# A change to a kernel

A Trainium2 kernel in Tile. Each change is traced through the code before it is run; then its result is given, and at the end why.

## The inputs

From the reference program:

~~~python
D_MODEL = 1024
BATCH = 1
SEQ = 2048
DEPTH = 2
N_A_LAYERS = DEPTH // 2
N_B_LAYERS = DEPTH - N_A_LAYERS
CHUNK = 128
A_EXPAND = 2
A_WIDTH = A_EXPAND * D_MODEL
A_GROUPS = 16
A_GROUP_DIM = A_WIDTH // A_GROUPS
HEAD_DIM = 64
N_Q_HEADS = D_MODEL // HEAD_DIM
N_KV_HEADS = max(1, N_Q_HEADS // 8)
Q_PER_KV = N_Q_HEADS // N_KV_HEADS
B_WIDTH = N_Q_HEADS * HEAD_DIM
KV_WIDTH = N_KV_HEADS * HEAD_DIM
WINDOW = 128
ROPE_THETA = 10000.0
EPS = 1e-5
kernel_name = "yoco_gmlp_swa_sink_hybrid"
_drawn_inputs = setup_inputs
def setup_inputs(seed: int = 0) -> dict:
    key = jax.random.key(seed)
    ks = jax.random.split(key, 20)
    f32 = jnp.float32
    nrm = lambda k, shp, sc: jax.random.normal(k, shp, f32) * sc
    return {
        "x": nrm(ks[0], (BATCH, SEQ, D_MODEL), 1.0),
        "a_norm_g": 1.0 + nrm(ks[1], (N_A_LAYERS, D_MODEL), 0.02),
        "a_w_in": nrm(ks[2], (N_A_LAYERS, D_MODEL, 3 * A_WIDTH), D_MODEL ** -0.5),
        "a_ln_g": 1.0 + nrm(ks[3], (N_A_LAYERS, A_WIDTH), 0.02),
        "a_ln_b": nrm(ks[4], (N_A_LAYERS, A_WIDTH), 0.02),
        "a_ws": nrm(ks[5], (N_A_LAYERS, A_GROUPS, CHUNK, CHUNK), 0.5 * CHUNK ** -0.5),
        "a_bs": 1.0 + nrm(ks[6], (N_A_LAYERS, A_GROUPS, CHUNK), 0.02),
        "a_w_out": nrm(ks[7], (N_A_LAYERS, A_WIDTH, D_MODEL), 0.5 * A_WIDTH ** -0.5),
        "kv_norm_g": 1.0 + nrm(ks[8], (D_MODEL,), 0.02),
        "w_kv": nrm(ks[9], (D_MODEL, 2 * KV_WIDTH), D_MODEL ** -0.5),
        "b_kv": nrm(ks[10], (2 * KV_WIDTH,), 0.02),
        "b_norm_g": 1.0 + nrm(ks[11], (N_B_LAYERS, D_MODEL), 0.02),
        "b_w_in": nrm(ks[12], (N_B_LAYERS, D_MODEL, 2 * B_WIDTH), D_MODEL ** -0.5),
        "b_bq": nrm(ks[13], (N_B_LAYERS, B_WIDTH), 0.02),
        "b_sinks": nrm(ks[14], (N_B_LAYERS, N_Q_HEADS), 1.0),
        "b_w_out": nrm(ks[15], (N_B_LAYERS, B_WIDTH, D_MODEL), B_WIDTH ** -0.5),
        "final_norm_g": 1.0 + nrm(ks[16], (D_MODEL,), 0.02),
    }
def setup_inputs(seed=0):
    import zlib
    import numpy as np
    out = dict(_drawn_inputs(seed))
    spreads = {}
    factors = {'a_norm_g': 5.861,
     'a_ln_g': 8.0,
     'a_ln_b': 8.0,
     'a_bs': 8.0,
     'kv_norm_g': 8.0,
     'b_kv': 4.956,
     'b_norm_g': 8.0,
     'b_bq': 8.0,
     'b_sinks': 64.0,
     'final_norm_g': 8.179}
    for name, (base, spread) in spreads.items():
        noise = np.random.default_rng([zlib.crc32(name.encode()), seed]).standard_normal(out[name].shape)
        drawn = base * np.exp(spread * noise) if base else spread * noise
        out[name] = __import__('jax').numpy.asarray(drawn.astype(out[name].dtype))
    for name, factor in factors.items():
        out[name] = (out[name] * factor).astype(out[name].dtype)
    return out
~~~

## The kernel

This version passes the check below. Parts that the changes do not touch are left out, as marked.

~~~python
import heapq
from collections import deque
from contextlib import ExitStack
import numpy as np
import concourse.bass as bass
import concourse.tile as tile
from concourse import mybir
from concourse._compat import with_exitstack
from concourse.masks import make_identity
F32 = mybir.dt.float32
F32R = mybir.dt.float32r
I32 = mybir.dt.int32
AF = mybir.ActivationFunctionType
ALU = mybir.AluOpType
P = 128
S = 2048
D = 1024
KD = D // P
TB = 512
NB = S // TB
TT = TB // P
AW = 2048
NJ = AW // P
NQ = 4
HD = 64
RING = 9
EPS = 1e-5
SC = HD ** -0.5
NEG = -3.0e38
TH = 2
# ... lines 31 to 37 stand in the diff
RN1 = 4
RN2 = 5
TAIL1 = 3
TAIL2 = 4
TAIL_POOL = ()
GATE_ENG = 'V'
STEPS = ("11", "12", "s2", "s1", "s3", "s4", "22")
PLAIN = ("11", "12", "21", "22")
PIECES = "k00 k01 q00 q01 g00 q10 q11 g01 q20 q21 g10 q30 q31 g11 g20 g21 g30 g31".split()
PIECES2 = ("k00 k01 q00 q01 g00 g01 q10 q11 g10 g11 o00 o01 o02 o03 o04 q20 q21 g20 g21 q30 q31 g30 g31 "
           "o05 o06 o07").split()
# ... lines 49 to 56 stand in the diff
def trunk(ctx: ExitStack, tc: tile.TileContext, xT, wv, wug, wao, wkv, wqg, wbo, wbn, wsT, bs, gains, lngb,
          bq, bkv, sinks, rot, rotT, masks, out):
    nc = tc.nc
    V, A, G, PE = nc.vector, nc.scalar, nc.gpsimd, nc.tensor
    glob = ctx.enter_context(tc.tile_pool(name="glob", bufs=1))
    xcg = ctx.enter_context(tc.tile_pool(name="xcg", bufs=1))
    sm = ctx.enter_context(tc.tile_pool(name="sm", bufs=6))
    psum = ctx.enter_context(tc.tile_pool(name="psum", bufs=8, space=bass.MemoryType.PSUM))
    dram = ctx.enter_context(tc.tile_pool(name="dram", bufs=1, space=bass.MemoryType.DRAM))
    hD = [[dram.tile([P, TB], F32, name=f"h{b}_{k}", tag=f"h{b}_{k}") for k in range(KD)] for b in range(NB)]
    rD = [dram.tile([P, TB], F32, name=f"r{b}", tag=f"r{b}") for b in range(NB)]
    pD = [[dram.tile([P, TB], F32, name=f"p{b}_{k}", tag=f"p{b}_{k}") for k in range(KD)] for b in range(NB)]
    rxD = [dram.tile([P, TB], F32, name=f"rx{b}", tag=f"rx{b}") for b in range(NB)]
    vD = [[dram.tile([P, 2 * TT, 512], F32, name=f"v{i}_{c}", tag=f"v{i}_{c}") for c in range(4)] for i in range(2)]
    wscD = [dram.tile([P, 4, 2, P], F32, name=f"wsc{q}", tag=f"wsc{q}") for q in range(4)]
# ... lines 72 to 79 stand in the diff
        nc.sync.dma_start(dst, src)
    def slot(dt=F32):
        return gen[0].tile([P, TB], dt, name="s", tag="s")
    def bank():
        return psum.tile([P, 512], F32, name="ps", tag="ps")
    ident = glob.tile([P, P], F32, name="ident")
    make_identity(nc, ident)
    ident_r = glob.tile([P, P], F32R, name="ident_r")
    V.tensor_copy(ident_r, ident)
# ... lines 89 to 99 left out
    A.activation(warm, neghalf, AF.Square)
# ... lines 101 to 103 left out
    def split(hi, lo, src, lo_eng=None):
        A.copy(hi, src)
        (lo_eng or V).tensor_tensor(lo, src, hi.bitcast(F32), ALU.subtract)
    def mm3(ps, ah, al, bh, bl, first, last):
        PE.matmul(ps, ah, bh, start=first, stop=False)
        PE.matmul(ps, ah, bl, start=False, stop=False)
        PE.matmul(ps, al, bh, start=False, stop=last)
    def mm3c(ps, ah, al, bh, bl, first):
        PE.matmul(ps, ah, bh, start=first, stop=False, skip_group_check=True)
        PE.matmul(ps, ah, bl, start=False, stop=False, skip_group_check=True)
        PE.matmul(ps, al, bh, start=False, stop=True, skip_group_check=True)
    now = [0]
    events = []
    def at(when, fn):
        heapq.heappush(events, (when, len(seq), fn))
        seq.append(0)
    seq = []
    def after(n, fn):
        at(now[0] + n, fn)
# ... lines 123 to 126 left out
    order = []
    for i in range(2):
        if i == 0:
            order += [wv[c // 2, 2 * (c % 2) + k // 4, k % 4] for c in range(4) for _ in range(2) for k in range(KD)]
        else:
            order += [wv[g, PLAIN.index(n), k] if n in PLAIN else sumD[2 * g + k // 2][int(n[1]) - 1][:, k % 2, :]
                      for g in range(2) for n in STEPS for k in range(4)]
        order += [(n, wug, j) for j0 in (0, 1, 2, 3, 8, 9, 10, 11) for n in STEPS for j in (j0, j0 + 4)]
        order += [(n, wao, j) for j0 in (0, 2, 4, 6) for n in STEPS for j in (j0, j0 + 1)]
    for b in range(NB):
# ... lines 137 to 143 stand in the diff
                order += wqgD[2 * i:2 * i + 2]
            elif kind == "g":
                order.append(wqgD[8 + 2 * i + j])
    order += [wbo[i] for i in range(8)]
    ready = deque()
    wraw = [None]
    pos = [0]
    wtag = [0]
    def fetch():
        if pos[0] >= len(order):
            return
        src = order[pos[0]]
        pos[0] += 1
        if isinstance(src, tuple) or src.shape[-1] == 512:
            ready.append(fetch_a(src))
            return
        w = xcg.tile([P, 2048], F32R, name="w", tag=("s2h", "s2l", "s1h", "s1l")[wtag[0] % 4])
        wtag[0] += 1
        wh, wl = w[:, :1024], w[:, 1024:]
        if src.shape[-1] == 2048:
            G.dma_start(w, src)
        else:
            for z in range(2):
                zs = slice(z * 512, (z + 1) * 512)
                raw = slot()
                load(raw, src[:, zs])
                split(wh[:, zs], wl[:, zs], raw)
        ready.append((wh, wl))
    units = {}
    def fetch_a(src):
        def rd(src):
            t = wraw[0].tile([P, 512], F32, name="w_raw", bufs=RAW_A)
            load(t, src)
# ... lines 177 to 190 left out
        if n == "12":
            u["12"] = rd(q[1])
            w = split_a(u["12"])
            G.tensor_tensor(u["22"], u["21"], u["22"], ALU.add)
            G.tensor_tensor(u["21"], u["11"], u["21"], ALU.subtract)
            G.tensor_tensor(u["11"], u["22"], u["11"], ALU.subtract)
            G.tensor_tensor(u["12"], u["12"], u["11"], ALU.subtract)
# ... lines 198 to 204 left out
    def weights():
        while len(ready) < LOOKAHEAD:
            if pos[0] >= len(order):
# ... lines 208 to 210 left out
    def sumsq_step(acc, src, eng=G):
        sq = slot()
        A.activation(sq, src, AF.Square)
        if acc is None:
            return sq
        eng.tensor_tensor(acc, acc, sq, ALU.add)
        return acc
    def by_token(mean, n):
        dg = slot()[:, :n * P].rearrange("p (c t) -> p c t", c=n)
        idb = ident[:, None, :].broadcast_to([P, n, P])
        V.tensor_tensor(dg, mean.rearrange("p (c t) -> p c t", c=n), idb, ALU.mult)
        m4 = sm.tile([P, n], F32, name="m4")
        V.tensor_reduce(m4, dg, mybir.AxisListType.X, ALU.add)
        V.tensor_scalar(m4, m4, EPS, None, ALU.add)
        r4 = sm.tile([P, n], F32, name="r4")
        G.tensor_tensor(r4, m4, neghalf.broadcast_to([P, n]), ALU.pow)
        return r4, dg, idb
    def rnorm(acc, done, wait=RN1, wait2=RN2, on_r4=None):
        ah, al = slot(F32R), slot(F32R)
        split(ah, al, acc, G)
        def first():
# ... lines 232 to 234 left out
            r4, _, idb = by_token(ps, TT)
# ... lines 236 to 254 left out
            after(wait2, second)
        after(wait, first)
    def proj(xh, xl):
        wh, wl = weights()
        ps = bank()
# ... lines 260 to 266 left out
    def hn_steps(b, hh, hl):
        box = []
# ... lines 269 to 288 left out
    with ExitStack() as actx:
# ... lines 290 to 298 left out
        def new_set(n):
            pool = xca if n in ("s3", "s4", "22") else xcg
            X[n] = [pool.tile([P, 4 * TB], F32R, name="x" + z, tag=n + z) for z in "hl"]
        def load_set(key, n):
            tiles = []
            for k in range(4):
                t = slot()
                load(t, setD[key][n][:, k])
                tiles.append(t)
            def second():
                new_set(n)
                for k in range(4):
                    ks = slice(k * TB, (k + 1) * TB)
                    split(X[n][0][:, ks], X[n][1][:, ks], tiles[k])
            after(1, second)
        def combos(q11, q12, q21, q22, key, k):
            put = lambda n, t: G.dma_start(setD[key][n][:, k], t)
            put("11", q11)
            put("12", q21)
            put("s4", q22)
            yield
            t1, t2 = slot(), slot()
            G.tensor_tensor(t1, q12, q11, ALU.subtract)
            put("s1", t1)
            G.tensor_tensor(t2, q22, t1, ALU.subtract)
            put("s2", t2)
            yield
            t3, t4 = slot(), slot()
            G.tensor_tensor(t3, q22, q12, ALU.subtract)
            put("s3", t3)
            G.tensor_tensor(t4, q21, t2, ALU.subtract)
            put("22", t4)
            yield
        def load_consts(q):
            w, c = slot(), slot()
            w3 = w.rearrange("p (j t) -> p j t", j=4)
            load(w3, wsT[:, 4 * q:4 * q + 4, :])
            load(c, bs[q * 512:(q + 1) * 512].partition_broadcast(P))
            def first():
                G.affine_select(out=w3, in_=w3, pattern=[[0, 4], [1, P]], base=0, channel_multiplier=-1,
                                compare_op=ALU.is_ge, fill=0.0)
            def second():
                ps = bank()
                PE.matmul(ps, ones, w, start=True, stop=True)
                for i in range(4):
                    ts, j = slice(i * P, (i + 1) * P), 4 * q + i
                    V.scalar_tensor_tensor(c[:, ts], ps[:, ts], ln_b[:, j:j + 1], c[:, ts], ALU.mult, ALU.add)
                for i, z in enumerate((w, c)):
                    G.dma_start(wscD[q][:, :, i, :], z.rearrange("p (j t) -> p j t", j=4))
            after(2, first)
            after(5, second)
        def stat_steps(b):
            acc = [None]
            tiles = {}
            def fetch_x(k):
                tiles[k] = slot()
                load(tiles[k], xT[b, k])
            def step(k):
                acc[0] = sumsq_step(acc[0], tiles.pop(k), V)
                if k == KD - 1:
                    rnorm(acc[0], lambda r: G.dma_start(rxD[b], r))
            return [lambda k=k: (k < KD and fetch_x(k), k > 1 and step(k - 2)) for k in range(KD + 2)]
        def x_steps(sb, k, tag):
            qs, its = [], []
            def begin():
                if sb == 0:
                    t = xcg.tile([P, 2048], F32, name="xq", tag=tag)
                    qs.extend(t[:, i * TB:(i + 1) * TB] for i in range(4))
                else:
                    qs.extend(slot() for _ in range(4))
                if sb:
                    for i, z in enumerate(qs):
                        load(z, xT[2 + i // 2, k + 4 * (i % 2)])
                    rs.extend(slot() for _ in range(2))
                    for h in range(2):
                        load(rs[h], rxD[2 + h])
                else:
                    rs.extend(r0[h] for h in range(2))
            rs = []
            def norm(i):
                h, n = i // 2, k + 4 * (i % 2)
                if sb:
# ... lines 381 to 387 stand in the diff
                norm(2 * h + 1)
            def step():
                if not its:
# ... lines 391 to 420 stand in the diff
            z = i % 2
# ... lines 422 to 430 stand in the diff
                def fourth():
                    for i, t in enumerate((hi.bitcast(F32), w)):
                        G.dma_start(dst[:, i * 1024 + z * 512:i * 1024 + (z + 1) * 512], t)
                after(1, fourth)
            after(6, third)
        def chain_of(width, product, keep, done, on_step):
            a = [bank() for _ in range(width)]
            product(a, "11", True)
            p1 = keep(a, 11)
            on_step(0)
            c = [bank() for _ in range(width)]
            product(c, "12", True)
            done(11, c, p1)
# ... lines 444 to 447 left out
            c = [bank() for _ in range(width)]
# ... lines 449 to 452 left out
            done(22, a, p5)
            on_step(4)
            product(c, "s4", False)
            done(12, c, u2)
            on_step(5)
            product(a, "22", False)
            done(21, a, None)
            on_step(6)
        def copies(banks, quarter):
            out = []
            for ps in banks:
                t = slot()
                A.copy(t, ps)
                out.append(t)
            return out
        def by_columns(banks, n, first):
            xh, xl = X[n]
            for ps in banks:
                wh, wl = weights()
                for k in range(4):
                    cs, ts = slice(k * P, (k + 1) * P), slice(k * TB, (k + 1) * TB)
                    mm3c(ps, wh[:, cs], wl[:, cs], xh[:, ts], xl[:, ts], first and k == 0)
                half()
        def by_tokens(banks, n, first):
            xh, xl = X[n]
            for k in range(4):
                wh, wl = weights()
                for t, ps in enumerate(banks):
                    ts = slice(k * TB + t * P, k * TB + (t + 1) * P)
                    mm3c(ps, xh[:, ts], xl[:, ts], wh, wl, first and k == 0)
                half()
        def vphase(sb):
            st = [sm.tile([P, 4, 6], F32, name="bst", bufs=16) for _ in range(2 * TT)]
            for g in range(2):
                def done(quarter, banks, old):
                    col, ch = 2 * g + quarter // 10 - 1, TT * (quarter % 10 - 1)
                    for t, ps in enumerate(banks):
                        if old:
                            v = old[t]
                            V.tensor_tensor(v, ps, v, ALU.add)
                        else:
                            v = slot()
                            A.copy(v, ps)
                        V.bn_stats(st[ch + t][:, col, :], v)
                        G.dma_start(vD[sb][col][:, ch + t, :], v)
                chain_of(TT, by_tokens, copies, done, lambda s: None)
            return moments(st)
        def vphase_first():
            st = [sm.tile([P, 4, 6], F32, name="bst", bufs=16) for _ in range(2 * TT)]
            for c in range(4):
                for h in range(2):
                    banks = [bank() for _ in range(TT)]
                    for k in range(KD):
                        wh, wl = weights()
                        for t, ps in enumerate(banks):
                            ts = slice(t * P, (t + 1) * P)
                            mm3(ps, fx[h, k][0][:, ts], fx[h, k][1][:, ts], wh, wl, k == 0, k == KD - 1)
                        half()
                    for t, ps in enumerate(banks):
                        v = slot()
                        A.activation(v, ps, AF.Copy, scale=r4[h][:, t:t + 1])
                        A.dma_start(vD[0][c][:, TT * h + t, :], v)
# ... lines 515 to 545 left out
        def ug_pair(sb, kh, jj, ln, pend, next_set, ahead):
            js = (8 * kh + jj, 8 * kh + jj + 4)
            us, sgs = [[None, None] for _ in js], [[None, None] for _ in js]
            vs = []
            def done(quarter, banks, old):
                h = quarter % 10 - 1
                for i, ps in enumerate(banks):
# ... lines 553 to 555 left out
                    else:
                        t = old[i]
                        V.tensor_tensor(t, ps, t, ALU.add)
                        if quarter == 22:
                            A.activation(t, t, AF.Silu)
                    (us if quarter < 20 else sgs)[i][h] = t
            def on_step(s):
                if pend:
                    gate(pend, ln, s)
                if s == 4:
                    vs.extend(load_v(sb, j) for j in js)
# ... lines 567 to 572 left out
            chain_of(2, by_columns, copies, done, on_step)
            return dict(js=js, us=us, sgs=sgs, vs=vs, key=(f"Y{kh}_", sb), jj=jj)
        def gate(pend, ln, s):
            if s < 2:
                mix(pend["js"][s], ln, *pend["vs"][s], pend["us"][s], pend["sgs"][s])
# ... lines 578 to 583 left out
        def res_loads(sb, kh, m, quarter):
            out = []
            for n in (2 * m, 2 * m + 1):
                b, n = 2 * sb + quarter % 10 - 1, n + 4 * (quarter // 10 - 1)
                t = slot()
                load(t, pD[b][n] if kh else xT[b, n])
                out.append(t)
            return out
        def out_pair(sb, kh, m, acc, next_set, pend, ln, res, ahead):
            ns = (2 * m, 2 * m + 1)
            def keep(banks, quarter):
                out = res.pop(quarter)
                for ps, t in zip(banks, out):
                    V.tensor_tensor(t, ps, t, ALU.add)
                return out
            def done(quarter, banks, old):
                if old is None:
                    old = keep(banks, quarter)
                else:
                    for ps, t in zip(banks, old):
                        V.tensor_tensor(t, ps, t, ALU.add)
                for i, t in enumerate(old):
                    b, n = 2 * sb + quarter % 10 - 1, ns[i] + 4 * (quarter // 10 - 1)
                    if kh == 0:
                        G.dma_start(pD[b][n], t)
                    else:
                        G.dma_start(hD[b][n], t)
                        acc[b % 2] = sumsq_step(acc[b % 2], t)
            def on_step(s):
                if pend:
                    gate(pend, ln, s)
                if s in (0, 1, 4):
                    q = {0: 12, 1: 22, 4: 21}[s]
                    res[q] = res_loads(sb, kh, m, q)
# ... lines 618 to 623 left out
            chain_of(2, by_columns, keep, done, on_step)
# ... lines 625 to 629 left out
        def first_x(h, k):
            t = slot()
            load(t, xT[h, k])
            return t
        def first_split(h, k, t):
            ks = slice((k % 4) * TB, (k % 4 + 1) * TB)
            hi, lo = (z[:, ks] for z in quarter[h, k // 4])
            A.activation(hi, t, AF.Copy, scale=a_g[:, k:k + 1])
            V.scalar_tensor_tensor(lo, t, a_g[:, k:k + 1], hi.bitcast(F32), ALU.mult, ALU.subtract)
            fx[h, k] = hi, lo
        box = [None, None]
        gl = [None]
        def in_turn(fn):
            if gl[0] is None:
                gl[0] = fn().ins
                return
# ... lines 646 to 657 stand in the diff
        for k in range(KD):
            xs.append(first_x(0, k))
            if k in FIRST_W:
                fetch()
            first_split(0, k, xs[k])
        load(lngb_sb, lngb)
        for k in range(KD):
            after(ST0 + k // 2, lambda k=k: first_stat(0, k, xs[k], 1))
        ys = []
        for k in range(KD):
# ... lines 668 to 677 stand in the diff
        for i, n in ((50, "11"), (53, "12"), (58, "s1"), (60, "s3"), (62, "s2")):
            after(i, lambda n=n: load_set(("X", 0), n))
        for sb in range(2):
            if sb:
                for i in range(36):
                    after(3 + 3 * i // 2, lambda i=i: prescale(i))
                ln = vphase(sb)
            else:
                ln = vphase_first()
                load_set(("X", 0), "s4")
# ... lines 688 to 697 stand in the diff
                for k in range(4):
                    for i, f in enumerate(x_steps(1, k, None)):
                        after(14 * (k + 3) + 5 + i, f)
            def ahead(kh, m, sb=sb, res=res):
                res[11] = res_loads(sb, kh, m, 11)
            for kh in range(2):
                for jj in range(4):
                    last = kh == 1 and jj == 3
                    pend = ug_pair(sb, kh, jj, ln, pend, ("Y0_", sb) if last else None, (lambda: ahead(0, 0)) if last else None)
            acc = [None, None]
            for kh in range(2):
                for m in range(2):
                    nxt = None
                    if m == 1:
                        nxt = ("Y1_", sb) if kh == 0 else ("X", 1) if sb == 0 else None
                    if sb and kh and m:
                        hn0 = ([], [])
                        for k, (f, g) in enumerate(zip(*hn_steps(0, *hn0))):
                            after(6 + k, f)
                            after(6 + k, g)
                    nx = 2 * kh + m + 1
                    out_pair(sb, kh, m, acc, nxt, pend, ln, res, (lambda: ahead(nx // 2, nx % 2)) if nx < 4 else None)
                    pend = None
            for h in range(2):
                rnorm(acc[h], lambda r, b=2 * sb + h: G.dma_start(rD[b], r))
    gen[0] = ctx.enter_context(tc.tile_pool(name="gen", bufs=GEN_B))
    bc = ctx.enter_context(tc.tile_pool(name="bc", bufs=1))
    qp = ctx.enter_context(tc.tile_pool(name="qp", bufs=5))
    msk = bc.tile([P, 3, P], F32, name="msk")
    nc.sync.dma_start(msk, masks)
    bq_sb = bc.tile([P, 2, KD], F32, name="bq_sb")
    nc.sync.dma_start(bq_sb, bq)
    bkv_sb = bc.tile([P, 256], F32, name="bkv_sb")
    nc.sync.dma_start(bkv_sb, bkv.partition_broadcast(P))
    sink_sb = bc.tile([P, 16], F32, name="sink_sb")
    nc.sync.dma_start(sink_sb, sinks.partition_broadcast(P))
# ... lines 734 to 739 stand in the diff
        sn = tab[:, 1, t0:t0 + nt, None, :].broadcast_to([P, nt, nh, HD])
        n = nt * nh * HD
        a, bb = slot()[:, :n], slot()[:, :n]
        av, bv = (z.rearrange("p (t h d) -> p t h d", t=nt, h=nh) for z in (a, bb))
        V.tensor_tensor(av, src, cs, ALU.mult)
        V.tensor_tensor(bv, src, sn, ALU.mult)
        a2, b2 = (z.rearrange("p (n f d) -> p n f d", f=2, d=32) for z in (a, bb))
        V.tensor_tensor(a2[:, :, 0, :], a2[:, :, 0, :], b2[:, :, 1, :], ALU.subtract)
        V.tensor_tensor(a2[:, :, 1, :], a2[:, :, 1, :], b2[:, :, 0, :], ALU.add)
        return a
    def natural(ps, t2, t, w2, hh, hl):
        for k in range(KD):
            wh, wl = w2[k // 4]
            ks = slice((k % 4) * 256, (k % 4 + 1) * 256)
            ts = slice(t * P, (t + 1) * P)
            mm3(ps[:, t2 * 256:(t2 + 1) * 256], hh[k][:, ts], hl[k][:, ts], wh[:, ks], wl[:, ks], k == 0, k == KD - 1)
        half()
    def kv_piece(b, tp, w2, hh, hl, tab):
        if not w2:
            w2.extend([weights(), weights()])
        ps = bank()
        for t2 in range(2):
            natural(ps, t2, 2 * tp + t2, w2, hh, hl)
        kvs = slot()
        kv3 = kvs.rearrange("p (t n) -> p t n", t=2)
        V.tensor_tensor(kv3, ps.rearrange("p (t n) -> p t n", t=2), bkv_sb[:, None, :].broadcast_to([P, 2, 256]),
                        ALU.add)
# ... lines 767 to 772 stand in the diff
            ks = slot(F32R).rearrange("p (h s r d) -> p h s r d", h=2, s=2, r=2)
            src = kr[:, t2, :, None, :].broadcast_to([P, 2, 2, HD])
            A.copy(ks[:, :, 0], src)
            V.tensor_tensor(ks[:, :, 1], src, ks[:, :, 0].bitcast(F32), ALU.subtract)
            kss.append(ks)
# ... lines 778 to 783 stand in the diff
                pst = bank().bitcast(F32R)
                for i in range(4):
                    PE.transpose(pst[:, i * P:(i + 1) * P], kss[t2][:, i // 2, i % 2].rearrange("p r d -> p (r d)"),
                                 ident_r)
                A.copy(kst[:, :, :, sl, :], pst.bitcast(F32).rearrange("p (h s k) -> p h s k", h=2, s=2))
        after(K_T, turn)
    def q_piece(j, hh, hl, qT, tabT):
        ps = proj(hh, hl)
        a, r = slot(), slot()
        for to in range(0, P, 32):
            fr = to ^ 32
            A.copy(r[to:to + 32], ps[fr:fr + 32])
        V.scalar_tensor_tensor(a, ps, bq_sb[:, 0, j:j + 1], tabT[0], ALU.add, ALU.mult)
        V.scalar_tensor_tensor(r, r, bq_sb[:, 1, j:j + 1], tabT[1], ALU.add, ALU.mult)
        V.tensor_tensor(a, a, r, ALU.add)
        for h in range(2):
            t = slot(F32R)
            s, o = slice(h * HD, (h + 1) * HD), slice((1 - h) * HD, (2 - h) * HD)
            A.copy(t[s], a[s])
            V.tensor_tensor(t[o], a[s], t[s].bitcast(F32), ALU.subtract)
            qT[2 * j + h] = t
    def g_piece(i, sg, hh, hl):
        A.copy(sg[:, i, :], proj(hh, hl))
    def scores(b, q, t, qT):
        c = b * TT + t
        cur, prv = c % RING, (c - 1) % RING
        ic = int(cur != 0)
        band = slice(0, RING, RING - 1) if cur == 0 else slice(prv, cur + 1)
        kv = q // 2
        mx = sm.tile([P, 4], F32, name="mx")
        den = sm.tile([P, 4], F32, name="den")
        pn = slot()
        pss = []
        for par in range(2):
            ps = bank()
            for i in range(2):
# ... lines 820 to 822 left out
                PE.matmul(o, lq, kst[:, kv, 0, band, :], start=True, stop=False)
                PE.matmul(o, lq, kst[:, kv, 1, band, :], start=False, stop=True)
            s4 = ps.rearrange("p (i a k) -> p i a k", i=2, a=2)
            own, sel = s4[:, :, ic, :], s4[:, :, 1 - ic, :]
            if c == 0:
                V.copy_predicated(sel, msk[:, 1, None, :].broadcast_to([P, 2, P]).bitcast(I32),
                                  msk[:, 2, None, :].broadcast_to([P, 2, P]))
            V.copy_predicated(sel, msk[:, 0, None, :].broadcast_to([P, 2, P]).bitcast(I32), own)
            V.tensor_reduce(mx[:, 2 * par:2 * par + 2], sel, mybir.AxisListType.X, ALU.max)
            pss.append(sel)
        sk = sink_sb[:, 4 * q:4 * q + 4]
        m = sm.tile([P, 4], F32, name="m")
        V.scalar_tensor_tensor(m, mx, SC, sk, ALU.mult, ALU.max)
        nm = sm.tile([P, 4], F32, name="nm")
        V.tensor_scalar(nm, m, -1.0, None, ALU.mult)
        es = sm.tile([P, 4], F32, name="es")
        V.tensor_tensor(es, sk, m, ALU.subtract)
        for i in range(4):
            A.activation(pn[:, i * P:(i + 1) * P], pss[i // 2][:, i % 2, :], AF.Exp, bias=nm[:, i:i + 1], scale=SC,
                         accum_out=den[:, i:i + 1])
        A.activation(es, es, AF.Exp)
        V.tensor_tensor(den, den, es, ALU.add)
        rd = sm.tile([P, 4], F32, name="rd")
        V.reciprocal(rd, den)
        p4 = pn.rearrange("p (h k) -> p h k", h=4)
        G.tensor_tensor(p4, p4, rd[:, :, None].broadcast_to([P, 4, P]), ALU.mult)
        return pn, (cur, prv)
    def turn_p(pn):
# ... lines 851 to 875 stand in the diff
        A.copy(ov[64:128], pod[0:64])
        V.tensor_tensor(ov[0:64], pe[0:64], ov[0:64], ALU.add)
        V.tensor_tensor(ov[64:128], pod[64:128], ov[64:128], ALU.add)
    def gated(q, o, sg):
        A.activation(sg, sg, AF.Silu)
        YE = {'V': V, 'G': G}[GATE_ENG]
        YE.tensor_tensor(o, o, sg, ALU.mult)
    def split_y(q, o, yh, yl):
        for i in range(2):
            h, l = slot(F32R), slot(F32R)
            split(h, l, o[:, i, :])
            yh[2 * q + i], yl[2 * q + i] = h, l
    def out_pieces(b, yh, yl):
# ... lines 889 to 894 left out
        def piece(n):
            t = nxt.pop() if nxt else load_h(n)
            ps = proj(yh, yl)
            if n + 1 < KD:
                nxt.append(load_h(n + 1))
            V.tensor_tensor(t, ps, t, ALU.add)
            acc[0] = sumsq_step(acc[0], t, G)
            G.dma_start(fD[b][n], t)
            if n == KD - 1:
                rnorm(acc[0], done)
        def done(r):
            def first(n):
                t = slot()
                nc.sync.dma_start(t, fD[b][n])
                after(2, lambda: second(n, t))
            def second(n, t):
                V.scalar_tensor_tensor(t, t, f_g[:, n:n + 1], r, ALU.mult, ALU.mult)
                nc.sync.dma_start(out[n * P:(n + 1) * P, b * TB:(b + 1) * TB], t)
            for n in range(KD):
                after(1 + n, lambda n=n: first(n))
        return [lambda n=n: piece(n) for n in range(KD)]
    def outproj_b(b, yh, yl):
        hf, acc = [], [None]
        def finish(n, ps):
            t = slot()
            nc.sync.dma_start(t, hD[b][n])
            V.tensor_tensor(t, ps, t, ALU.add)
            hf.append(t)
            acc[0] = sumsq_step(acc[0], t, V)
            A.activation(t, t, AF.Copy, scale=f_g[:, n:n + 1])
        pss = [bank() for _ in range(4)]
        for u in range(4):
            wh, wl = weights()
            for n in range(4):
                for c2 in range(2):
                    c = 2 * u + c2
                    cs = slice(c2 * 512 + n * P, c2 * 512 + (n + 1) * P)
                    mm3(pss[n], wh[:, cs], wl[:, cs], yh[c], yl[c], c == 0, c == KD - 1)
# ... lines 933 to 936 left out
        ws = [weights() for _ in range(4)]
        for n in range(4, KD):
            t = slot()
            nc.sync.dma_start(t, hD[b][n])
            hf.append(t)
        def tail_norm(hs):
            box = []
            def first():
                ps = bank()
                PE.matmul(ps[:, :256], inv_d, acc[0][:, hs], start=True, stop=True)
                r4, dg, idb = by_token(ps[:, :256], 2)
                V.tensor_tensor(dg, idb, r4[:, :, None].broadcast_to([P, 2, P]), ALU.mult)
                box.append(dg)
            def second():
                ps = bank()
                PE.matmul(ps[:, :256], ones, box[0], start=True, stop=True)
                r = slot()[:, :256]
                A.copy(r, ps[:, :256])
                box.append(r)
            def third():
                r = box[1]
                for n in range(KD):
                    eng = G if n in TAIL_POOL else V
                    eng.tensor_tensor(hf[n][:, hs], hf[n][:, hs], r, ALU.mult)
                    nc.sync.dma_start(out[n * P:(n + 1) * P, b * TB + hs.start:b * TB + hs.stop], hf[n][:, hs])
            return first, second, third
        for th in range(2):
            hs = slice(th * 256, (th + 1) * 256)
            for n in range(4, KD):
                wh, wl = ws[n - 4]
                ps = bank()[:, :256]
                for c in range(KD):
                    cs = slice(c * P, (c + 1) * P)
                    mm3(ps, wh[:, cs], wl[:, cs], yh[c][:, hs], yl[c][:, hs], c == 0, c == KD - 1)
                half()
                t = hf[n][:, hs]
                V.tensor_tensor(t, ps, t, ALU.add)
                sq = slot()[:, :256]
                A.activation(sq, t, AF.Square)
                V.tensor_tensor(acc[0][:, hs], acc[0][:, hs], sq, ALU.add)
                A.activation(t, t, AF.Copy, scale=f_g[:, n:n + 1])
            first, second, third = tail_norm(hs)
            if th == 0:
                after(TAIL1, first)
                after(TAIL2, second)
# ... lines 982 to 987 left out
    for b in range(NB):
        tab = slot().rearrange("p (a t d) -> p a t d", a=2, t=TT)
        nc.sync.dma_start(tab, rot[b])
        tabT = [slot(), slot()]
        for i in range(2):
            nc.sync.dma_start(tabT[i], rotT[b, i])
        hh, hl = hn0
        qT, yh, yl = {}, {}, {}
        os_, sgs = {}, {}
        kvw = []
        h0 = now[0]
        halves_done = [0] * NQ
        def finish_quad(q, done=halves_done, os_=os_, sgs=sgs, yh=yh, yl=yl, last_block=b + 1 == NB):
            done[q] += 1
            if done[q] == 2:
                gated(q, os_[q], sgs[q])
                if last_block:
                    split_y(q, os_[q], yh, yl)
        def attend(i, b=b, qT=qT, os_=os_, finish_quad=finish_quad):
            q, t = divmod(i, TT)
            if t == 0:
                os_[q] = qp.tile([P, 2, TB], F32, name="o")
            sp, halves = scores(b, q, t, qT)
            def second():
                pT = turn_p(sp)
                def third():
                    values(q, t, pT, halves, os_[q])
                    if t == TT - 1:
# ... lines 1016 to 1021 stand in the diff
            hn0 = ([], [])
            for k, (f, g) in enumerate(zip(*hn_steps(b + 1, *hn0))):
                at(h0 + HN0[b > 0] + k, f)
                at(h0 + (36 if b == 0 else 46 + 3 * k / 8), g)
        for p in PIECES2 if b else PIECES:
            kind, i, j = p[0], int(p[1]), int(p[2])
            if kind == "k":
# ... lines 1029 to 1036 stand in the diff
                q_piece(2 * i + j, hh, hl, qT, tabT)
            else:
                if j == 0:
                    sgs[i] = qp.tile([P, 2, TB], F32, name="sg", bufs=3)
                g_piece(j, sgs[i], hh, hl)
                if j == 1:
                    finish_quad(i)
        prev, ys = os_, (yh, yl)
    outproj_b(NB - 1, yh, yl)
    while events:
        half()
def _layout(i):
    f = lambda n: np.asarray(i[n], np.float32) if np.asarray(i[n]).dtype == np.float32 else np.asarray(i[n])
    c = np.ascontiguousarray
    x = f("x")[0]
    w_in, w_out = f("a_w_in")[0], f("a_w_out")[0]
    bw_in, bw_out = f("b_w_in")[0], f("b_w_out")[0]
    w_kv = f("w_kv")
    a = {}
    a["xT"] = c(x.reshape(NB, TB, KD, P).transpose(0, 2, 3, 1))
    wv = w_in[:, AW:2 * AW].reshape(2, 4, P, 2, 2, 512)
    a["wv"] = c(wv.transpose(3, 4, 0, 1, 2, 5)).reshape(2, 4, 4, P, 512)
# ... lines 1059 to 1069 left out
    a["wbn"] = c(bw_out.reshape(KD, P, KD, P).transpose(2, 1, 0, 3)).reshape(8, P, 1024)
# ... lines 1071 to 1079 left out
    inv = np.power(np.float32(10000.0), -np.arange(0, HD, 2, dtype=np.float32) / np.float32(HD)).astype(np.float32)
# ... lines 1081 to 1083 left out
    ct = cs.reshape(NB, TB, 2, HD).transpose(0, 2, 3, 1).copy()
    ct[:, 1, :HD // 2] *= -1
    a["rotT"] = c(np.concatenate([ct, ct], axis=2))
    a["rot"] = c(cs.reshape(NB, TT, P, 2, HD).transpose(0, 2, 3, 1, 4))
# ... lines 1088 to 1091 left out
_INS = ["xT", "wv", "wug", "wao", "wkv", "wqg", "wbo", "wbn", "wsT", "bs", "gains", "lngb", "bq", "bkv", "sinks",
        "rot", "rotT", "masks"]
def build(arrays):
    import concourse.bacc as _bacc
    nc = _bacc.Bacc("TRN2", target_bir_lowering=False, num_devices=1)
    args = [nc.dram_tensor(f"in_{n}", arrays[n].shape, F32, kind="ExternalInput").ap() for n in _INS]
    args.append(nc.dram_tensor("out_T", (D, S), F32, kind="ExternalOutput").ap())
# ... lines 1099 to 1107 left out
~~~

## The check

Each version is built for the chip and then run in the instruction-level simulator with its race detector on. The run must end, and the outputs must be finite and agree with the reference within bounds. A version can fail by a data race, a semaphore race, a deadlock, NaN or inf, wrong values, a read of memory that it has not written, or a refusal by the build. The simulator fills memory that was never written with NaN and refuses most reads of bytes that still belong to an earlier tile. Tile gives a tile its slot at its first write; tiles of one tag take their slots in the order in which the code first writes them, while other ready work may be reordered; a deadlock over slots is found when the kernel is built.

## Change 1, to the kernel above

~~~diff
--- before.py
+++ after.py
@@ -31,7 +31,7 @@
 W_BUFS = 4
 LOOKAHEAD = 3
 GEN_A = 18
-GEN_B = 37
+GEN_B = 35
 RAW_A = 12
 ST0 = 1
 FIRST_W = (0, 2, 5)
@@ -49,8 +49,10 @@
 ATT0 = [11 + 2.3 * i for i in range(16)]
 ATT1 = [13 + 3 * i for i in range(8)] + [37 + 2.8 * i for i in range(8)]
 ATT3 = [12 + 2.6 * i for i in range(8)] + [36 + 1.6 * i for i in range(4)] + [44.5 + 1.6 * i for i in range(4)]
+SUMS = (37, 41, 55, 58, 69, 72, 83, 86)
+Y_S = (10, 12, 14, 17)
 S_T = 4
-T_PV = 3
+T_PV = 4
 K_T = 5
 HN0 = (26, 40)
 @with_exitstack
@@ -72,8 +74,8 @@
     sumD = [[dram.tile([P, 2, 512], F32, name=f"su{i}_{n}", tag=f"su{i}_{n}") for n in range(4)] for i in range(4)]
     setD = {(s, i): {n: dram.tile([P, 4, TB], F32, name=f"{s}{i}_{n}", tag=f"{s}{i}_{n}") for n in STEPS}
             for s in ("X", "Y0_", "Y1_") for i in range(2)}
-    wbD = [dram.tile([P, 2048], F32, name=f"wb{i}", tag=f"wb{i}") for i in range(26)]
-    wkvD, wqgD, wboD = wbD[:2], wbD[2:18], wbD[18:]
+    wbD = [dram.tile([P, 2048], F32, name=f"wb{i}", tag=f"wb{i}") for i in range(18)]
+    wkvD, wqgD = wbD[:2], wbD[2:]
     fD = [[dram.tile([P, TB], F32, name=f"f{b}_{k}", tag=f"f{b}_{k}") for k in range(KD)] for b in range(NB)]
     gen = [None]
     def load(dst, src):
@@ -137,7 +139,7 @@
         for p in PIECES2 if b else PIECES:
             kind, i, j = p[0], int(p[1]), int(p[2])
             if kind == "o":
-                order.append(wboD[j])
+                order.append(wbn[j])
             elif kind == "k" and j == 0:
                 order += wkvD
             elif kind == "q" and j == 0:
@@ -381,7 +383,7 @@
                     V.scalar_tensor_tensor(qs[i], qs[i], a_g[:, n:n + 1], rs[h], ALU.mult, ALU.mult)
                 else:
                     hi, lo = fx[h, n]
-                    in_turn(lambda: G.tensor_tensor(qs[i], hi.bitcast(F32), lo.bitcast(F32), ALU.add))
+                    V.tensor_tensor(qs[i], hi.bitcast(F32), lo.bitcast(F32), ALU.add)
                     V.tensor_tensor(qs[i], qs[i], rs[h], ALU.mult)
             def norms(h):
                 norm(2 * h)
@@ -391,30 +393,21 @@
                     its.append(combos(qs[0], qs[2], qs[1], qs[3], ("X", sb), k))
                 next(its[0])
             return [begin, lambda: None, lambda: None, lambda: norms(0), lambda: norms(1), step, step, step]
-        def sum_job(i):
-            t = [xcg.tile([P, 2048], F32, name="qa", tag=tag) for tag in ("11h", "11l")]
-            a11, a12, a21, a22 = (t[z // 2][:, (z % 2) * 1024:(z % 2 + 1) * 1024] for z in range(4))
+        def sum_job(i, u):
+            a11, a12, a21, a22 = (slot() for _ in range(4))
             for t, q in ((a21, 2), (a22, 3), (a11, 0), (a12, 1)):
-                load(t.rearrange("p (u c) -> p u c", u=2),
-                     wv[i // 2, q, 2 * (i % 2):2 * (i % 2) + 2].rearrange("u p c -> p u c"))
-            after(2, lambda: quarter_sums(a11, a12, a21, a22, lambda n, t: G.dma_start(
-                sumD[i][n], t.rearrange("p (u c) -> p u c", u=2))))
-        def quarter_sums(a11, a12, a21, a22, put):
-            def tt(out, a, b, op):
-                for z in range(2):
-                    zs = slice(z * 512, (z + 1) * 512)
-                    in_turn(lambda: G.tensor_tensor(out[:, zs], a[:, zs], b[:, zs], op))
-            tt(a22, a21, a22, ALU.add)
-            put(0, a22)
-            tt(a21, a11, a21, ALU.subtract)
-            put(2, a21)
-            tt(a11, a22, a11, ALU.subtract)
-            put(1, a11)
-            tt(a12, a12, a11, ALU.subtract)
-            put(3, a12)
+                load(t, wv[i // 2, q, 2 * (i % 2) + u])
+            def tt(n, out, a, b, op):
+                G.tensor_tensor(out, a, b, op)
+                G.dma_start(sumD[i][n][:, u, :], out)
+            def sums():
+                tt(0, a22, a21, a22, ALU.add)
+                tt(2, a21, a11, a21, ALU.subtract)
+                tt(1, a11, a22, a11, ALU.subtract)
+                tt(3, a12, a12, a11, ALU.subtract)
+            after(3, sums)
         pre_jobs = [(wkv[i], wkvD[i], kv_g[:, 4 * i:4 * i + 4], 4) for i in range(2)]
         pre_jobs += [(wqg[i], wqgD[i], b_g, 8) for i in range(16)]
-        pre_jobs += [(wbn[i], wboD[i], None, 8) for i in range(8)]
         def prescale(i):
             src, dst, g, nk = pre_jobs[i // 2]
             nk //= 2
@@ -422,9 +415,8 @@
             w = slot()
             load(w, src[:, z * 512:(z + 1) * 512])
             w3 = w.rearrange("p (k n) -> p k n", k=nk)
-            if g is not None:
-                gb = g[:, z * nk:(z + 1) * nk, None].broadcast_to([P, nk, 512 // nk])
-                after(4, lambda: G.tensor_tensor(w3, w3, gb, ALU.mult))
+            gb = g[:, z * nk:(z + 1) * nk, None].broadcast_to([P, nk, 512 // nk])
+            after(4, lambda: G.tensor_tensor(w3, w3, gb, ALU.mult))
             def third():
                 hi = slot(F32R)
                 split(hi, w.bitcast(F32R), w)
@@ -646,12 +638,7 @@
             with tc.issue_after(gl[0]):
                 gl[0] = fn().ins
         def first_stat(h, k, t, wait):
-            if h and box[1]:
-                sq = slot()
-                A.activation(sq, t, AF.Square)
-                in_turn(lambda: G.tensor_tensor(box[1], box[1], sq, ALU.add))
-            else:
-                box[h] = sumsq_step(box[h], t, V)
+            box[h] = sumsq_step(box[h], t, V)
             if k == KD - 1:
                 rnorm(box[h], lambda r: r0.update({h: r}), wait, 4, lambda z: r4.update({h: z}))
         xs = []
@@ -668,10 +655,8 @@
             after(1 + k // 2, lambda k=k: ys.append(first_x(1, k)))
             after(3 + k // 2, lambda k=k: first_split(1, k, ys[k]))
             after(6 + k // 2, lambda k=k: first_stat(1, k, ys[k], 2))
-        for i in range(4):
-            after(14 + 9 * i, lambda i=i: sum_job(i))
         for k in range(4):
-            for i, f in enumerate(x_steps(0, k, ("12h", "12l")[k % 2])):
+            for i, f in enumerate(x_steps(0, k, ("12h", "12l", "s2h", "s2l")[k])):
                 after(17 + 8 * k + i, f)
         for q in range(4):
             after(14 + 4 * q, lambda q=q: load_consts(q))
@@ -688,10 +673,9 @@
                 load_set(("X", 0), "22")
             pend = None
             res = {}
-            if sb:
-                for i in range(16):
-                    after(114 + 3 * i, lambda i=i: prescale(36 + i))
             if sb == 0:
+                for i in range(8):
+                    after(SUMS[i], lambda i=i: sum_job(i // 2, i % 2))
                 for b in range(2, 4):
                     for i, f in enumerate(stat_steps(b)):
                         after(3 + 16 * (b - 2) + 3 * i // 2, f)
@@ -734,6 +718,9 @@
     kst = bc.tile([P, 2, 2, RING, P], F32R, name="kst")
     vst = bc.tile([P, RING, 2, 2, HD], F32R, name="vst")
     V.memset(kst[:, :, :, RING - 1, :].bitcast(F32), 0.0)
+    vdt = bc.tile([P, RING, 2, 2, HD], F32R, name="vdt")
+    vl = bc.tile([P, P], F32, name="vl")
+    V.memset(vl, 0.0)
     V.memset(vst[:, RING - 1].bitcast(F32), 0.0)
     def rope(src, nh, t0, nt, tab):
         cs = tab[:, 0, t0:t0 + nt, None, :].broadcast_to([P, nt, nh, HD])
@@ -767,6 +754,10 @@
         c0 = b * TT + 2 * tp
         kr = rope(kv3[:, :, 0:P].rearrange("p t (h d) -> p t h d", h=2), 2, 2 * tp, 2, tab)
         kr = kr.rearrange("p (t h d) -> p t h d", t=2, h=2)
+        vd = slot()[:, :256].rearrange("p (t n) -> p t n", t=2)
+        V.tensor_tensor(vd[:, 0], kv3[:, 0, P:2 * P], vl, ALU.subtract)
+        V.tensor_tensor(vd[:, 1], kv3[:, 1, P:2 * P], kv3[:, 0, P:2 * P], ALU.subtract)
+        A.copy(vl, kv3[:, 1, P:2 * P])
         kss = []
         for t2 in range(2):
             sl = (c0 + t2) % RING
@@ -778,6 +769,9 @@
             vsrc = kv3[:, t2, P:2 * P].rearrange("p (h d) -> p h d", h=2)
             A.copy(vst[:, sl, :, 0, :], vsrc)
             V.tensor_tensor(vst[:, sl, :, 1, :], vsrc, vst[:, sl, :, 0, :].bitcast(F32), ALU.subtract)
+            dsrc = vd[:, t2].rearrange("p (h d) -> p h d", h=2)
+            A.copy(vdt[:, sl, :, 0, :], dsrc)
+            V.tensor_tensor(vdt[:, sl, :, 1, :], dsrc, vdt[:, sl, :, 0, :].bitcast(F32), ALU.subtract)
         def turn():
             for t2 in range(2):
                 sl = (c0 + t2) % RING
@@ -851,25 +845,27 @@
         ps = bank()
         for i in range(4):
             PE.transpose(ps[:, i * P:(i + 1) * P], pn[:, i * P:(i + 1) * P], ident)
-        h_, l_ = slot(), slot()
-        A.activation(h_.bitcast(F32R), ps, AF.Copy)
-        V.tensor_tensor(l_, ps, h_, ALU.subtract)
-        pT = []
-        for sign, base in ((1, 0), (-1, -1)):
-            for x in (h_, l_):
-                y = slot(F32R)
-                G.affine_select(out=y.rearrange("p (h q) -> p h q", h=4), in_=x.rearrange("p (h q) -> p h q", h=4),
-                                pattern=[[0, 4], [sign, P]], base=base, channel_multiplier=-sign,
-                                compare_op=ALU.is_ge, fill=0.0)
-                pT.append(y)
+        h_, l_ = slot(F32R), slot(F32R)
+        A.activation(h_, ps, AF.Copy)
+        V.tensor_tensor(l_, ps, h_.bitcast(F32), ALU.subtract)
+        pT = [h_, l_]
+        for x in (h_, l_):
+            y = slot(F32R)
+            G.affine_select(out=y.rearrange("p (h q) -> p h q", h=4),
+                            in_=x.bitcast(F32).rearrange("p (h q) -> p h q", h=4), pattern=[[0, 4], [1, P]], base=0,
+                            channel_multiplier=-1, compare_op=ALU.is_ge, fill=0.0)
+            pT.append(y)
         return [pT[:2], pT[2:]]
     def values(q, t, pT, halves, o):
         kv = q // 2
+        cur, prv = halves
         po = bank()
-        for ck in range(2):
-            w = vst[:, halves[ck], kv].rearrange("p r d -> p (r d)")
-            for i, x in enumerate(pT[ck]):
-                PE.matmul(po, w, x, start=ck + i == 0, stop=ck + i == 2)
+        n = 0
+        for v, pair in ((vst[:, prv, kv], pT[0]), (vdt[:, cur, kv], pT[1])):
+            w = v.rearrange("p r d -> p (r d)")
+            for x in pair:
+                PE.matmul(po, w, x, start=n == 0, stop=n == 3)
+                n += 1
         ov = o[:, :, t * P:(t + 1) * P]
         pe, pod = (po[:, i * 256:(i + 1) * 256].rearrange("p (i q) -> p i q", i=2) for i in range(2))
         A.copy(ov[0:64], pe[64:128])
@@ -1016,6 +1012,9 @@
                         finish_quad(q)
                 after(T_PV, third)
             after(S_T, second)
+        if b:
+            for q in range(NQ):
+                at(h0 + Y_S[q], lambda q=q, prev=prev, ys=ys: split_y(q, prev[q], *ys))
         for i in range(16):
             at(h0 + (ATT0, ATT1, ATT1, ATT3)[b][i], lambda i=i, f=attend: f(i))
         if b + 1 < NB:
@@ -1029,8 +1028,6 @@
                 kv_piece(b, j, kvw, hh, hl, tab)
             elif kind == "o":
                 if j == 0:
-                    for q in range(NQ):
-                        split_y(q, prev[q], *ys)
                     outs = out_pieces(b - 1, *ys)
                 outs[j]()
             elif kind == "q":
~~~

### Trace

1. The diff, in order.
- GEN_B 37→35: `gen` tag "s" in the second phase.
- SUMS and Y_S are new; T_PV goes 3→4.
- wbD shrinks 26→18 DRAM tiles and wboD disappears.
- Piece "o" fetches `wbn[j]`, width 1024.
- x_steps, sb=0: the hi+lo sum moves from G to V.
- sum_job(i,u) works on four slots instead of `qa` tiles in 11h/11l.
- prescale loses its g=None case, its eight wbn jobs and the 16 sb=1 calls.
- first_stat always uses V.
- `xq` tags become 12h, 12l, s2h, s2l.
- `bc` gains `vdt` [P,9,2,2,64] F32R and `vl` [P,128] F32.
- kv_piece computes `vd` and fills vdt.
- turn_p keeps the unmasked pair plus one masked pair.
- values runs four matmuls over vst[prv] and vdt[cur].
- split_y moves to `h0 + Y_S[q]`.

2. wboD. Its former readers were the "o" pieces only, now `order.append(wbn[j])`. The shape is (8,P,1024), so `src.shape[-1] == 2048` is false and fetch takes the else arm: two slots, `load`, `split` into wh/wl. The bytes are those prescale used to write, in the same z order. pre_jobs is 2+16=18, and `prescale(i)` for i in 0..35 gives i//2 = 0..17, so every wkvD and wqgD tile is still written.

3. sum_job. For i=0,u=0: a21, a22, a11, a12 come from wv[0,q,0]. Then a22=a21+a22→n 0; a21=a11−a21→n 2; a11=a22−a11→n 1; a12=a12−a11→n 3. These are the old formulas. The last trip is i=3,u=1: wv[1,q,3]. The reader takes `sumD[2*g + k//2][..][:, k%2, :]`, and both u columns are written. The jobs fire at 37..86 in the first set's ug phase, while the sums are first read in the second set's fetches. Is each put safe against the next in-place write? a22 is read by its DMA and by `tt(1,...)`, but never overwritten; the same holds for the others. Four slots out of 18 are held for three half-steps.

4. xq in s2h/s2l: k=2 begins at 33, k=3 at 41, ending near 48. `load_set(("X",0),"s2")` fires at 62. Whether the first set's `quarter` tiles use those tags is in left-out lines; that stays undecided.

5. V sum in norm: hi and lo are both SBUF at partition 0, and the output is SBUF. Removing in_turn drops only an ordering on G; the data edges remain tracked by Tile.

6. Attention algebra. The transposed p has k on partitions and q free. The old masks kept q−k≥0 for halves[0]=cur and k−q−1≥0 for prv. The new result is p·v[prv] + mask(q−k≥0)·p·(v[cur]−v[prv]), which equals v[cur] on q≥k and v[prv] elsewhere. pT[:2] is the unmasked pair, matched to vst[prv]; pT[2:] is the masked one, matched to vdt[cur].

7. vdt contents. b=0, tp=0: vd[0]=v0−vl=v0, since vl is zeroed; vd[1]=v1−v0; then vl=v1. tp=1: vd[0]=v2−v1. Block 1 starts with v4−v3, and the last trip gives v15−v14. Slots go c%9, so chunk 9 reuses slot 0, just as vst does. For c=0, prv is slot 8, memset to zero in vst. vdt[8] is first read at c=8, after chunk 8's write. The read of vl precedes `A.copy(vl, ...)` in code order, and Tile orders that pair.

8. PSUM group: n=0 has start, n=3 has stop, with four matmuls to one bank. Output rows 0..63 come from the hi half and 64..127 from lo, as the additions below expect. The affine_select source is an SBUF slot, so GpSimd never meets PSUM. V reads ps as its only PSUM input.

9. split_y timing. Block 0 has two kv pieces and 16 others, near 40 half-steps if proj makes two. Its attention ends at 45.5+4+4=53.5, thus 13.5 into block 1, before Y_S[3]=17. The 5 "o" buffers hold four old and os_[0] at 13; os_[1] comes at 25, after the last split. "o00" comes near 20, so yh is filled. The order holds on that count.

10. Slots: turn_p now takes 4 instead of 6, against a pool two smaller; y takes 16, qT up to 16, tables 3. q2 and q3 pieces come after o04, when quads 0 and 1 have scored. No certain cycle is visible.

11. Space in the second phase, bytes per partition. The change adds vdt 9·2·2·64·4=9216 and vl 512, and frees 2·2048=4096: net +5632. That needs a full sum.
- xcg: tags 11, 12, s1, s2, each h and l, 8·8192=65536.
- gen: 35·2048=71680 → 137216.
- kst: 2·2·9·128·4=18432 → 155648.
- vst 9216, vdt 9216 → 174080.
- vl 512, msk 1536, bq_sb 64, bkv_sb 1024, sink_sb 64 → 177280.
- qp: o 5·4096=20480, sg 3·4096=12288 → 210048.

12. `glob` and `sm` stay open. ident and ident_r are 1024 → 211072. `sm` has bst at 16·96=1536 → 212608. m4, r4, mx, den, m, nm, es, rd are eight tags, 6 buffers of at least 16 bytes: 768 → 213376. The Trainium skill's SBUF page puts usable space at 224 KiB less the 16 KiB descriptor scratch, 208 KiB = 212992. The total already exceeds it by a few hundred bytes without ones, inv_d, gains or moments tiles. If ones and inv_d are full [P,P] tiles, 1024 more gives 214400, and padding small tiles to 32 bytes adds 768: 215168.

13. Does the same count contradict the passing version? Before, 215168−5632=209536, under about 212,800 with about 3,300 left for gains and the unprinted small tiles. So the count is consistent with the old kernel fitting, and 5632 exceeds that remainder. Can pools overlap? glob, xcg and sm are entered on ctx and live to the end; the actx pools are closed before gen is reopened and are not counted. Every counted pool is alive together.

14. Weighing. The arithmetic of attention, the sums and the weight path closes. Slot pressure and the s2 tags are possible troubles only. The space overrun is met first, at the build, on every schedule; its doubt is the exact size of the reserve, since setup lines are left out. The forecast is that the build refuses the kernel for lack of SBUF.

Verdict before the run: the build refuses it (chance of passing: 36 in 100).

### Result

The version was refused by the build.

~~~text
ValueError: Not enough space for pool "qp" with 32 kb per partition, max_allocated=0 in MemoryType.SB. There was 27.90625 kb per partition left
  Pool allocated at kernel.py:709
  line 1102, in kernel: nc = build(arrays)
  line 1097, in build: trunk(tc, *args)
~~~

## Trying a fix

Step 12 found the overrun: "qp" asks 32 kb, 27.90625 remain, 4192 bytes short. Splits ending by 19 precede `os_[0]`'s next first write, 20, so four "o" buffers serve; eight vdt chunks suffice. Also, `Y_S[3]` precedes block 0's final values (likely 18); whether s2 tags hold quarters stays undecided.

~~~diff
--- before.py
+++ after.py
@@ -51,5 +51,5 @@
 ATT3 = [12 + 2.6 * i for i in range(8)] + [36 + 1.6 * i for i in range(4)] + [44.5 + 1.6 * i for i in range(4)]
 SUMS = (37, 41, 55, 58, 69, 72, 83, 86)
-Y_S = (10, 12, 14, 17)
+Y_S = (10, 12, 14, 19)
 S_T = 4
 T_PV = 4
@@ -657,5 +657,5 @@
             after(6 + k // 2, lambda k=k: first_stat(1, k, ys[k], 2))
         for k in range(4):
-            for i, f in enumerate(x_steps(0, k, ("12h", "12l", "s2h", "s2l")[k])):
+            for i, f in enumerate(x_steps(0, k, ("12h", "12l", "11h", "11l")[k])):
                 after(17 + 8 * k + i, f)
         for q in range(4):
@@ -707,5 +707,5 @@
     gen[0] = ctx.enter_context(tc.tile_pool(name="gen", bufs=GEN_B))
     bc = ctx.enter_context(tc.tile_pool(name="bc", bufs=1))
-    qp = ctx.enter_context(tc.tile_pool(name="qp", bufs=5))
+    qp = ctx.enter_context(tc.tile_pool(name="qp", bufs=4))
     msk = bc.tile([P, 3, P], F32, name="msk")
     nc.sync.dma_start(msk, masks)
@@ -719,5 +719,5 @@
     vst = bc.tile([P, RING, 2, 2, HD], F32R, name="vst")
     V.memset(kst[:, :, :, RING - 1, :].bitcast(F32), 0.0)
-    vdt = bc.tile([P, RING, 2, 2, HD], F32R, name="vdt")
+    vdt = bc.tile([P, 8, 2, 2, HD], F32R, name="vdt")
     vl = bc.tile([P, P], F32, name="vl")
     V.memset(vl, 0.0)
@@ -771,6 +771,7 @@
             V.tensor_tensor(vst[:, sl, :, 1, :], vsrc, vst[:, sl, :, 0, :].bitcast(F32), ALU.subtract)
             dsrc = vd[:, t2].rearrange("p (h d) -> p h d", h=2)
-            A.copy(vdt[:, sl, :, 0, :], dsrc)
-            V.tensor_tensor(vdt[:, sl, :, 1, :], dsrc, vdt[:, sl, :, 0, :].bitcast(F32), ALU.subtract)
+            dl = (c0 + t2) % 8
+            A.copy(vdt[:, dl, :, 0, :], dsrc)
+            V.tensor_tensor(vdt[:, dl, :, 1, :], dsrc, vdt[:, dl, :, 0, :].bitcast(F32), ALU.subtract)
         def turn():
             for t2 in range(2):
@@ -841,5 +842,5 @@
         p4 = pn.rearrange("p (h k) -> p h k", h=4)
         G.tensor_tensor(p4, p4, rd[:, :, None].broadcast_to([P, 4, P]), ALU.mult)
-        return pn, (cur, prv)
+        return pn, (c % 8, prv)
     def turn_p(pn):
         ps = bank()
~~~

"qp" shrinks to 28 kb and vdt returns 1 kb, so 28.90625 kb covers it with 0.90625 to spare. A vdt chunk is read only as cur, and chunk c+8 is written two blocks later, after its last read. The split at 19 still precedes "o00", likely at 20. Tags 11h and 11l were vacated by `qa` and are reloaded at 50. The remaining risk is a slot deadlock in 35 slots, which left-out lines keep from being fully counted. Chance of passing: 70 in 100.

The patched version passed the check.

The run confirms the space cure: `qp` now asks 28672 bytes and `vdt` returns 1024. The patched version was not run on a chip. It gives up one spare "o" buffer. `Y_S` and the move from s2 to 11 tags guessed at left-out lines; neither was tested alone, so neither is proven. Lowering `GEN_B` to 32 would also cover the space, at three slots' cost; not run.

## Why change 1 failed

A pool must fit in the bytes left when it is allocated; the message gives the rule. The change adds 9216 for `vdt` and 512 for `vl` and gives back 4096: net +5632. The previous kernel, with the same `qp`, had 28576 + 5632 − 32768 = 1440 bytes to spare. That slack protected it, and the shortage is the net growth less that slack.

On a chip. The build refuses this version, so no program exists and nothing reaches a chip.

The trace in hindsight. The trace's forecast was right, by the real cause. Step 11's net +5632 decided it, and steps 12 and 13 carried it to the limit. Step 12 rested on an assumed limit of 212992, step 13 on one of about 212,800 and on guessed shapes for `ones` and `inv_d`; the result settles that doubt with the exact shortage.

Step 9 is false in "near 40 half-steps": two kv pieces and 16 others at two each make 36, if `proj` makes two, which is in left-out lines. Then 53.5 falls 17.5 into block 1, after `Y_S[3]` = 17, so the step's "The order holds on that count" fails: the last `values` of quad 3 would likely come after its `split_y`. The patched version moves that split to 19; no run shows whether 17 would have failed. The step also counts `os_[0]` as held at 13 and `os_[1]` at 25, which are the `tile()` calls: a tile takes its slot at its first write, which `values` makes eight half-steps later, near 21 and 33.

Step 10 is also too early in "when quads 0 and 1 have scored": on the same count "o04" ends at 4 + 8·2 + 5·2 = 30, while `ATT1` puts the last scores of quad 1 at 13 + 3·7 = 34, so the first q2 piece comes before them in blocks 1 and 2.

To carry over. When a change adds tiles or cuts buffers in pools that are alive together, add both sides in bytes and compare the net growth with the previous kernel's slack. When it moves a consumer to a fixed time, recount the half-steps of the block before it.
